# Schedule tuning: chunk start times in the gated-linear-attention phase, placement of the small-constant setup, and the weight-split setting for the second attention head

A Trainium2 kernel in Tile, reviewed for correctness before it was run.

## The reference

~~~python
import math
import jax, jax.numpy as jnp
from jax import lax
import numpy as np
D_MODEL = 1024
BATCH = 1
SEQ = 1024
DEPTH = 2
DEC_BATCH = 8
DEC_SEQ = 8
PAST_LEN = 512
PAGE_SIZE = 128
H_A = 8
DH_A = 64
DV_A = 2 * DH_A
W_A = H_A * DV_A
G_B = 8
CHUNK_B = 128
W_B = D_MODEL
CG_B = W_B // G_B
H_C = 4
DK_C = D_MODEL // 2 // H_C
DV_C = D_MODEL // H_C
W_C = H_C * DV_C
GATE_RANK = 16
GLA_TAU = 16.0
GLA_CHUNK = 64
N_BUCKETS = 32
MAX_DISTANCE = 128
Q_BLOCK = 128
EPS = 1e-6
N_EVEN = (DEPTH + 1) // 2
N_ODD = DEPTH // 2
IN0 = 2 * H_A * 2 * DH_A + 2 * W_A + 3 * W_B
IN1 = 2 * H_C * DK_C + 2 * W_C + GATE_RANK
kernel_name = 'hybrid_diffattn_sgmlp_gla_step'
def rms_norm(x, g):
    xf = x.astype(jnp.float32)
    y = xf * lax.rsqrt(jnp.mean(xf * xf, axis=-1, keepdims=True) + EPS)
    return (y * g.astype(jnp.float32)).astype(x.dtype)
def layer_norm(x, g, b):
    xf = x.astype(jnp.float32)
    xc = xf - jnp.mean(xf, axis=-1, keepdims=True)
    y = xc * lax.rsqrt(jnp.mean(xc * xc, axis=-1, keepdims=True) + EPS)
    return (y * g.astype(jnp.float32) + b.astype(jnp.float32)).astype(x.dtype)
def t5_bucket(dist):
    n = jnp.maximum(dist, 0)
    max_exact = N_BUCKETS // 2
    nf = jnp.maximum(n, 1).astype(jnp.float32)
    large = max_exact + (jnp.log(nf / max_exact) / math.log(MAX_DISTANCE / max_exact)
                         * (N_BUCKETS - max_exact)).astype(jnp.int32)
    large = jnp.minimum(large, N_BUCKETS - 1)
    return jnp.where(n < max_exact, n, large)
def diff_attn_block(q, k, v, q_pos, k_pos, rel_bias, lam):
    s = jnp.einsum('bqhcd,bkhcd->bhcqk', q, k).astype(jnp.float32)
    bias = rel_bias[t5_bucket(q_pos[:, None] - k_pos[None, :])]
    s = s + jnp.transpose(bias, (2, 0, 1)).astype(jnp.float32)[None, :, None]
    causal = k_pos[None, :] <= q_pos[:, None]
    s = jnp.where(causal, s, -jnp.inf)
    p = jax.nn.softmax(s, axis=-1)
    a = p[:, :, 0] - lam * p[:, :, 1]
    return jnp.einsum('bhqk,bkhe->bqhe', a.astype(v.dtype), v)
def diff_attention(q, k, v, q_pos, k_pos, rel_bias, lam):
    b, lq = q.shape[0], q.shape[1]
    if lq <= Q_BLOCK:
        return diff_attn_block(q, k, v, q_pos, k_pos, rel_bias, lam)
    nb = -(-lq // Q_BLOCK)
    pad = nb * Q_BLOCK - lq
    qp = jnp.pad(q, ((0, 0), (0, pad), (0, 0), (0, 0), (0, 0)))
    pp = jnp.pad(q_pos, (0, pad), mode='edge')
    qb = jnp.moveaxis(qp.reshape(b, nb, Q_BLOCK, *q.shape[2:]), 1, 0)
    pb = pp.reshape(nb, Q_BLOCK)
    ob = lax.map(lambda blk: diff_attn_block(blk[0], k, v, blk[1], k_pos, rel_bias, lam), (qb, pb))
    o = jnp.moveaxis(ob, 0, 1).reshape(b, nb * Q_BLOCK, *ob.shape[3:])
    return o[:, :lq]
def chunk_spatial(v, sp_w, sp_b):
    b, l, g, cg = v.shape
    nc = -(-l // CHUNK_B)
    vp = jnp.pad(v, ((0, 0), (0, nc * CHUNK_B - l), (0, 0), (0, 0)))
    vc = vp.reshape(b, nc, CHUNK_B, g, cg)
    w = sp_w * jnp.tril(jnp.ones((CHUNK_B, CHUNK_B), sp_w.dtype))
    out = jnp.einsum('gts,bcsge->bctge', w, vc) + jnp.transpose(sp_b)[None, None, :, :, None]
    return out.reshape(b, nc * CHUNK_B, g, cg)[:, :l]
def gla_chunked(q, k, v, log_a, s0):
    b, l, h, dk = q.shape
    dv = v.shape[-1]
    c = min(GLA_CHUNK, l)
    nc = -(-l // c)
    pad = nc * c - l
    def prep(t):
        t = jnp.pad(t.astype(jnp.float32), ((0, 0), (0, pad), (0, 0), (0, 0)))
        return jnp.moveaxis(t.reshape(b, nc, c, h, t.shape[-1]), 1, 0)
    qc, kc, vc, ac = prep(q), prep(k), prep(v), prep(log_a)
    tri = jnp.tril(jnp.ones((c, c), bool))[None, :, :, None, None]
    def step(s, inp):
        qi, ki, vi, ai = inp
        bc = jnp.cumsum(ai, axis=1)
        o_inter = jnp.einsum('bthk,bhkv->bthv', qi * jnp.exp(bc), s)
        diff = bc[:, :, None] - bc[:, None, :]
        decay = jnp.exp(jnp.where(tri, diff, -jnp.inf))
        att = jnp.einsum('bthk,btshk,bshk->bhts', qi, decay, ki)
        o_intra = jnp.einsum('bhts,bshv->bthv', att, vi)
        b_last = bc[:, -1]
        s_new = jnp.exp(b_last)[..., None] * s + jnp.einsum(
            'bshk,bshv->bhkv', ki * jnp.exp(b_last[:, None] - bc), vi)
        return s_new, o_inter + o_intra
    s_fin, oc = lax.scan(step, s0.astype(jnp.float32), (qc, kc, vc, ac))
    o = jnp.moveaxis(oc, 0, 1).reshape(b, nc * c, h, dv)[:, :l]
    return o, s_fin
def even_layer(x, k_past, v_past, offset, rel_bias, lam_init, norm_g, w_in, q_g, k_g, lam_p,
               sub_g, ln_g, ln_b, sp_w, sp_b, w_out):
    b, l, _ = x.shape
    hq = H_A * 2 * DH_A
    z = rms_norm(x, norm_g) @ w_in
    cuts = np.cumsum([hq, hq, W_A, W_A, W_B, W_B]).tolist()
    zq, zk, zv, ga, zu, zvb, gb = jnp.split(z, cuts, axis=-1)
    q = rms_norm(zq.reshape(b, l, H_A, 2, DH_A), q_g) * (DH_A ** -0.5)
    k = rms_norm(zk.reshape(b, l, H_A, 2, DH_A), k_g)
    v = zv.reshape(b, l, H_A, DV_A)
    if k_past is None:
        k_all, v_all = k, v
    else:
        k_all = jnp.concatenate([k_past.astype(k.dtype), k], axis=1)
        v_all = jnp.concatenate([v_past.astype(v.dtype), v], axis=1)
    q_pos = offset + jnp.arange(l, dtype=jnp.int32)
    k_pos = jnp.arange(k_all.shape[1], dtype=jnp.int32)
    lf = lam_p.astype(jnp.float32)
    lam = jnp.exp(jnp.sum(lf[0] * lf[1])) - jnp.exp(jnp.sum(lf[2] * lf[3])) + lam_init
    o = diff_attention(q, k_all, v_all, q_pos, k_pos, rel_bias, lam)
    o = rms_norm(o, sub_g) * (1.0 - lam_init)
    o_a = o.reshape(b, l, W_A) * jax.nn.silu(ga)
    u = jax.nn.gelu(zu, approximate=False)
    vb = layer_norm(jax.nn.gelu(zvb, approximate=False), ln_g, ln_b)
    mixed = chunk_spatial(vb.reshape(b, l, G_B, CG_B), sp_w, sp_b).reshape(b, l, W_B)
    o_b = u * mixed * jax.nn.silu(gb)
    y = x + jnp.concatenate([o_a, o_b], axis=-1) @ w_out
    return y, k, v, vb
def odd_layer(x, s0, norm_g, w_in, w_gate, b_gate, o_g, w_out):
    b, l, _ = x.shape
    hk = H_C * DK_C
    z = rms_norm(x, norm_g) @ w_in
    zq, zk, zv, g, za = jnp.split(z, [hk, 2 * hk, 2 * hk + W_C, 2 * hk + 2 * W_C], axis=-1)
    q = zq.reshape(b, l, H_C, DK_C) * (DK_C ** -0.5)
    k = zk.reshape(b, l, H_C, DK_C)
    v = zv.reshape(b, l, H_C, DV_C)
    log_a = jax.nn.log_sigmoid((za @ w_gate + b_gate).astype(jnp.float32)) / GLA_TAU
    o, s = gla_chunked(q, k, v, log_a.reshape(b, l, H_C, DK_C), s0)
    o = rms_norm(o.astype(x.dtype), o_g).reshape(b, l, W_C) * jax.nn.silu(g)
    y = x + o @ w_out
    return y, s
def setup_inputs(seed: int = 0) -> dict:
    key = jax.random.key(seed)
    ks = jax.random.split(key, 32)
    f = jnp.float32
    n_pages = PAST_LEN // PAGE_SIZE
    used = DEC_BATCH * n_pages
    n_pool = used + max(1, used // 4)
    def nrm(k, shape, s):
        return jax.random.normal(k, shape, f) * s
    page_table = jax.random.permutation(ks[5], n_pool)[:used].reshape(DEC_BATCH, n_pages).astype(jnp.int32)
    return {
        'x_prompt': nrm(ks[0], (BATCH, SEQ, D_MODEL), 1.0),
        'x_sample': nrm(ks[1], (DEC_BATCH, DEC_SEQ, D_MODEL), 1.0),
        'cache_k': nrm(ks[2], (N_EVEN, n_pool, PAGE_SIZE, H_A, 2, DH_A), 1.0),
        'cache_v': nrm(ks[3], (N_EVEN, n_pool, PAGE_SIZE, H_A, DV_A), 1.0),
        'state_gla': nrm(ks[4], (N_ODD, DEC_BATCH, H_C, DK_C, DV_C), 1.0),
        'page_table': page_table,
        'rel_bias': nrm(ks[6], (N_BUCKETS, H_A), 0.2),
        'norm0_g': 1.0 + nrm(ks[7], (N_EVEN, D_MODEL), 0.05),
        'w_in0': nrm(ks[8], (N_EVEN, D_MODEL, IN0), D_MODEL ** -0.5),
        'q_norm_g': 1.0 + nrm(ks[9], (N_EVEN, 2, DH_A), 0.05),
        'k_norm_g': 1.0 + nrm(ks[10], (N_EVEN, 2, DH_A), 0.05),
        'lam': nrm(ks[11], (N_EVEN, 4, DH_A), 0.1),
        'subln_g': 1.0 + nrm(ks[12], (N_EVEN, DV_A), 0.05),
        'ln_v_g': 1.0 + nrm(ks[13], (N_EVEN, W_B), 0.05),
        'ln_v_b': nrm(ks[14], (N_EVEN, W_B), 0.02),
        'spatial_w': nrm(ks[15], (N_EVEN, G_B, CHUNK_B, CHUNK_B), CHUNK_B ** -0.5),
        'spatial_b': 1.0 + nrm(ks[16], (N_EVEN, G_B, CHUNK_B), 0.02),
        'w_out0': nrm(ks[17], (N_EVEN, W_A + W_B, D_MODEL), (W_A + W_B) ** -0.5),
        'norm1_g': 1.0 + nrm(ks[18], (N_ODD, D_MODEL), 0.05),
        'w_in1': nrm(ks[19], (N_ODD, D_MODEL, IN1), D_MODEL ** -0.5),
        'w_gate': nrm(ks[20], (N_ODD, GATE_RANK, H_C * DK_C), GATE_RANK ** -0.5),
        'b_gate': nrm(ks[21], (N_ODD, H_C * DK_C), 0.1),
        'gla_norm_g': 1.0 + nrm(ks[22], (N_ODD, DV_C), 0.05),
        'w_out1': nrm(ks[23], (N_ODD, W_C, D_MODEL), W_C ** -0.5),
    }
def reference(x_prompt, x_sample, cache_k, cache_v, state_gla, page_table, rel_bias, norm0_g, w_in0,
              q_norm_g, k_norm_g, lam, subln_g, ln_v_g, ln_v_b, spatial_w, spatial_b, w_out0,
              norm1_g, w_in1, w_gate, b_gate, gla_norm_g, w_out1):
    xp, xs = x_prompt, x_sample
    db = xs.shape[0]
    past_len = page_table.shape[1] * cache_k.shape[2]
    kp_l, vp_l, ks_l, vs_l, vb_l, sp_l, ss_l = [], [], [], [], [], [], []
    for layer in range(DEPTH):
        j = layer // 2
        if layer % 2 == 0:
            lam_init = 0.8 - 0.6 * math.exp(-0.3 * layer)
            wts = (norm0_g[j], w_in0[j], q_norm_g[j], k_norm_g[j], lam[j], subln_g[j],
                   ln_v_g[j], ln_v_b[j], spatial_w[j], spatial_b[j], w_out0[j])
            xp, k_new, v_new, _ = even_layer(xp, None, None, 0, rel_bias, lam_init, *wts)
            k_past = cache_k[j, page_table].reshape(db, past_len, H_A, 2, DH_A)
            v_past = cache_v[j, page_table].reshape(db, past_len, H_A, DV_A)
            xs, k_s, v_s, vb_s = even_layer(xs, k_past, v_past, past_len, rel_bias, lam_init, *wts)
            kp_l.append(k_new)
            vp_l.append(v_new)
            ks_l.append(k_s)
            vs_l.append(v_s)
            vb_l.append(vb_s)
        else:
            wts = (norm1_g[j], w_in1[j], w_gate[j], b_gate[j], gla_norm_g[j], w_out1[j])
            s0 = jnp.zeros((xp.shape[0], H_C, DK_C, DV_C), jnp.float32)
            xp, s_p = odd_layer(xp, s0, *wts)
            xs, s_s = odd_layer(xs, state_gla[j], *wts)
            sp_l.append(s_p.astype(state_gla.dtype))
            ss_l.append(s_s.astype(state_gla.dtype))
    k_prompt = jnp.stack(kp_l)
    v_prompt = jnp.stack(vp_l)
    k_sample = jnp.stack(ks_l)
    v_sample = jnp.stack(vs_l)
    vb_sample = jnp.stack(vb_l)
    gla_prompt = jnp.stack(sp_l)
    gla_sample = jnp.stack(ss_l)
    return (xp, xs, k_prompt, v_prompt, k_sample, v_sample, vb_sample, gla_prompt, gla_sample)
_drawn_inputs = setup_inputs
def setup_inputs(seed=0):
    import zlib
    import numpy as np
    out = dict(_drawn_inputs(seed))
    spreads = {}
    factors = {'subln_g': 2.919, 'ln_v_b': 2.879, 'spatial_b': 7.395, 'gla_norm_g': 5.323}
    for name, (base, spread) in spreads.items():
        noise = np.random.default_rng([zlib.crc32(name.encode()), seed]).standard_normal(out[name].shape)
        drawn = base * np.exp(spread * noise) if base else spread * noise
        out[name] = __import__('jax').numpy.asarray(drawn.astype(out[name].dtype))
    for name, factor in factors.items():
        out[name] = (out[name] * factor).astype(out[name].dtype)
    return out
~~~

## The kernel before

This version passed the check below.

Parts that the change does not touch are left out, as marked.

~~~python
import math
from contextlib import ExitStack
import numpy as np
import concourse.bass as bass
import concourse.tile as tile
from concourse import mybir
from concourse._compat import with_exitstack
F32 = mybir.dt.float32
F32R = mybir.dt.float32r
I32 = mybir.dt.int32
AF = mybir.ActivationFunctionType
ALU = mybir.AluOpType
AX = mybir.AxisListType
PSUM = bass.MemoryType.PSUM
DRAM = bass.MemoryType.DRAM
D = 1024
SEQ = 1024
NS = 64
T = SEQ + NS
NT = 9
P = 128
KT = D // P
H = 8
DH = 64
NB = 8
NPG = 4
HC = 4
EPS = 1e-6
BIG = -1.0e30
LAM_INIT = 0.8 - 0.6 * math.exp(-0.3 * 0)
TAU = 16.0
CH = ((0, 384), (384, 384), (768, 320))
NPRE = 9
PRM = {'ktc': 'a', 'ev': 'p', 'ekm': 'p', 'qem': 'd', 'gm': 2, 'wp': (3, 6), 'at': 'a', 'LQ': 2, 'LS': 5, 'LA': 6, 'L2': 8, 'LO': 12, 'on': 'a', 'oT': 'a', 'qk4': 'p', 'kh': 'd', 'vt': 'a', 'qkc': 'a', 'sq': 'p', 'kg': 'p', 'at0': 'a', 'at1': 'a', 'qh': 'd', 'onm': 'd', 'TS': True, 'p0': 2, 'p1': 2, 'qkb': 3, 'qhb': 2, 'ksb': 3, 'lpq': 2, 'qd': 'a', 'vb': 16, 'atb': 2, 'onb': 4}
ON = (0, 3, 6)
QB = 3
QE = 2
OA = (0, 1, 8, 2, 3, 4, 5, 6, 7)
OO = (0, 1, 2, 3, 8, 4, 5, 6, 7)
TA = (1, 6, 11, 16, 21, 24, 31, 36, 41)
SA = 5
LG = 1
PB = 7
DO = (0, 0, 1, 1, 1, 3, 1, 1, 1)
TB = (35, 45, 49, 58, 67, 74, 82, 88)
TO = 49
T8 = 54
W0 = 37
W1 = 46
S8 = 3
LAG = (10, 7, 5, 3)
ML = 2
NU = 6
HG = 4
TK = (1, 3, 5, 6)
VL = 3
NW = 22
KW = 4
LEVELS = (64, 32, 16, 8, 4, 2, 1)
def rows(i):
    return P if i < NT - 1 else NS
def ap_of(a, off, dims):
    return bass.AP(a.tensor, a.offset + off, dims)
def backwards(a):
    (step, n), head = a.ap[-1], [list(e) for e in a.ap[:-1]]
    return bass.AP(a.tensor, a.offset + step * (n - 1), head + [[-step, n]])
@with_exitstack
def hybrid_step(
    ctx: ExitStack, tc: tile.TileContext,
    x_prompt, x_sample, cache_k, cache_v, state_gla, page_table, rel_bias, norm0_g, w_in0,
    q_norm_g, k_norm_g, lam, subln_g, ln_v_g, ln_v_b, spatial_w, spatial_b, w_out0,
    norm1_g, w_in1, w_gate, b_gate, gla_norm_g, w_out1,
    c_f32, c_onehot, c_lev,
    y_prompt, y_sample, k_prompt, v_prompt, k_sample, v_sample, vb_sample, gla_prompt, gla_sample,
):
    nc = tc.nc
    pe, act, dve, pool = nc.tensor, nc.scalar, nc.vector, nc.gpsimd
    G = {'a': act, 'd': dve, 'p': pool}
    def cpy(e, o, i_, scale=None):
        if e == 'a':
            act.activation(o, i_, AF.Copy, scale=scale) if scale is not None else act.copy(o, i_)
        elif scale is not None:
            G[e].tensor_scalar_mul(o, i_, scale)
        else:
            G[e].tensor_copy(o, i_)
    def f32(a):
        return a.bitcast(F32)
    def x_rows(i):
        if i < NT - 1:
            return x_prompt[0, i * P:(i + 1) * P, :]
        return x_sample.rearrange("b t d -> (b t) d")
    dram = ctx.enter_context(tc.tile_pool(name="dram", bufs=1, space=DRAM))
    oT_d = dram.tile([2 * KT, P, T], F32, name="oT_d")
    bias_d = dram.tile([H, 384], F32, name="bias_d")
    vb_d = dram.tile([T + NS, D], F32, name="vb_d")
    vbn_d = dram.tile([NS, D], F32, name="vbn_d")
    os_d = dram.tile([H - HG, P, NS], F32, name="os_d")
    v_d = dram.tile([T, D], F32, name="v_d")
    g_d = dram.tile([T, D], F32, name="g_d")
    y_d = dram.tile([T, D], F32, name="y_d")
    b_d = [dram.tile([P, HC * P], F32, name=f"b_d{i}") for i in range(NT)]
    qk_d = dram.tile([2 * HC, P, T], F32, name="qk_d")
    cp = ctx.enter_context(tc.tile_pool(name="cp", bufs=1))
    def const(shape, name, dt=F32):
        return cp.tile(shape, dt, name=name)
# ... lines 106 to 139 left out
    pw = lW.enter_context(tc.tile_pool(name="pw", bufs=1))
    WW = 384
    def load_w(w, row0, colsets, name, lo_pool=2):
# ... lines 143 to 147 left out
        for c, k0 in enumerate(range(0, KT, kstep)):
            nk = min(kstep, KT - k0)
            raw = pw.tile([P, nk, width], F32, tag="wr", name=f"{name}r{k0}", bufs=4)
            hi = pw.tile([P, nk, width], F32R, tag="wh", name=f"{name}h{k0}", bufs=9)
            lo = pw.tile([P, nk, width], F32R, tag="wl", name=f"{name}l{k0}", bufs=9)
# ... lines 153 to 166 left out
    if True:
        lm = l0.enter_context(ExitStack())
        mid = lm.enter_context(tc.tile_pool(name="mid", bufs=1, side="right"))
        qbd = mid.tile([P, H, NB, 2, 2, 8], F32, name="qbd")
        pool.memset(qbd, 0.0)
        ksT = mid.tile([P, H, NS], F32, name="ksT")
        vsm = mid.tile([NS, H, P], F32, name="vsm")
        biasS = mid.tile([P, 136], F32, name="biasS")
        px = l0.enter_context(tc.tile_pool(name="px", bufs=1))
        xh = [px.tile([P, KT, c[1]], F32R, tag=f"ch{n}", name=f"xh{n}") for n, c in enumerate(CH)]
        xl = [px.tile([P, KT, c[1]], F32R, tag=f"cl{n}", name=f"xl{n}") for n, c in enumerate(CH)]
        xs = px.tile([P, KT, P], F32R, tag="ys", name="xs")
# ... lines 179 to 186 left out
        def bias_setup(pp, ps, tb):
            rel = pp.tile([33, H], F32, name="rel", bufs=1)
            r31 = pp.tile([32, H], F32, name="r31", bufs=1)
            oh = pp.tile([33, 384], F32, tag="on", name="oh", bufs=PRM["onb"])
# ... lines 191 to 195 left out
            bps = ps.tile([P, 512], F32, tag="t", name="bps", bufs=3)
            pe.matmul(bps[:H, :384], rel, oh, start=True, stop=True)
            bsb = pp.tile([H, 384], F32, tag="on", name="bsb", bufs=PRM["onb"])
# ... lines 199 to 205 left out
        g2s = mid.tile([P, HG, NS], F32, name="g2s")
        du = [(h, n) for h in range(H) for n in range(len(CH))]
        Wg = {}
        def load_gate(h):
            if h < H and h not in Wg:
                Wg[h] = load_w(w_in0, 0, [(3 * D + h * P, P)], f"wg{h}")
        def gate_a(h, n, new):
            load_gate(h)
# ... lines 214 to 230 left out
        with ExitStack() as p1:
            pa = p1.enter_context(tc.tile_pool(name="pa", bufs=2))
            ps = p1.enter_context(tc.tile_pool(name="ps1", bufs=2, space=PSUM))
            tb = pa.tile([P, H, 256], F32, name="tb", bufs=1)
            gbc = pa.tile([P, D], F32, tag="oT", name="gbc", bufs=1)
# ... lines 236 to 241 left out
            def small_consts():
# ... lines 243 to 245 left out
                lamt = pa.tile([P, 4, DH], F32, tag="p0", name="lamt", bufs=PRM["p0"])
                nc.sync.dma_start(lamt, lam.rearrange("o f d -> o (f d)").broadcast_to([P, 4 * DH]).rearrange("p (f d) -> p f d", f=4))
                nc.sync.dma_start(n1g, norm1_g.rearrange("o (k p) -> p (o k)", p=P))
                lamp = pa.tile([P, 2, DH], F32, tag="p0", name="lamp", bufs=PRM["p0"])
# ... lines 250 to 258 left out
            def xprep(i):
                r = rows(i)
                xt = pa.tile([P, D], F32, tag="xt", name=f"xt{i}", bufs=2)
# ... lines 262 to 265 left out
                xn = pa.tile([P, D], F32, tag="at", name=f"xn{i}", bufs=PRM["atb"])
                ss = pa.tile([P, 1], F32, tag="ss0", name=f"ss0_{i}")
                act.activation(xn[:r], xt[:r], AF.Square, accum_out=ss[:r])
                rs = pa.tile([P, 1], F32, tag="rs0", name=f"rs0_{i}")
                rsqrt(rs[:r], ss[:r], 1, 1.0 / D)
                dve.scalar_tensor_tensor(xn[:r], xt[:r], rs[:r], gbc[:r], ALU.mult, ALU.mult)
                for half in range(2):
                    tp = ps.tile([P, 512], F32, tag="t", name=f"xtp{i}_{half}", bufs=3)
# ... lines 274 to 285 left out
            def qkv_tile(h, i, W):
                mp = ps.tile([P, 512], F32, tag="mm", name=f"qkv{h}_{i}", bufs=1)
# ... lines 288 to 290 left out
                st = pa.tile([P, 384], F32, tag="st", name=f"st{h}", bufs=1)
                sx = pa.tile([NS, 384], F32, tag="sx", name=f"sx{h}", bufs=1)
# ... lines 293 to 295 left out
            def qkv_post(h, i, mp, sx=None):
# ... lines 297 to 299 left out
                qk = pa.tile([P, 256], F32, tag="qk", name=f"qk{h}_{i}", bufs=PRM["qkb"])
                cpy(PRM['qkc'], qk[:r], mp[:r, :256])
                sq = pa.tile([P, 256], F32, tag="sq", name=f"sq{h}_{i}", bufs=1)
                act.activation(sq[:r], mp[:r, :256], AF.Square) if PRM['sq'] == 'a' else G[PRM['sq']].tensor_tensor(sq[:r], qk[:r], qk[:r], ALU.mult)
                s4 = pa.tile([P, 4], F32, tag="s4", name=f"s4{h}_{i}")
# ... lines 305 to 309 left out
                if i < NT - 1:
                    vt = pa.tile([P, P], F32, tag="v", name=f"v{h}_{i}", bufs=PRM["vb"])
# ... lines 312 to 324 left out
            def qk_trans(h, i, qk):
                r = rows(i)
                tp = ps.tile([P, 512], F32, tag="t", name=f"qkt{h}_{i}", bufs=3)
# ... lines 328 to 336 left out
                qs = pa.tile([P, 2, 2, P], F32R, tag="qs", name=f"qs{h}_{i}", bufs=PRM["qhb"])
                if i % KW == 0:
                    kts[h, i // KW] = pa.tile([P, 2, KW * P], F32R, tag="ks", name=f"ks{h}_{i}", bufs=PRM["ksb"])
# ... lines 340 to 349 left out
            def scores(h, i, qs):
                n = (i + 1) * P
                if i < 4:
                    st = ps.tile([P, 2, 512], F32, tag="s", name=f"s{h}_{i}")
                    sc = [st[:, 0, :], st[:, 1, :]]
                else:
                    sc = [ps.tile([P, 1024], F32, tag="s", name=f"s{h}_{i}_{c}") for c in range(2)]
                for j in range(i // KW + 1):
                    k0 = KW * P * j
                    w = min(KW * P, n - k0)
                    for c in range(2):
                        for l in range(2):
                            pe.matmul(sc[c][:, k0:k0 + w], qs[:, c, l], kts[h, j][:, c, :w], start=(l == 0), stop=(l == 1))
                nm = pa.tile([P, 2], F32, tag="nm", name=f"nm{h}_{i}")
                ss = pa.tile([P, 2], F32, tag="ss", name=f"ss{h}_{i}")
                pt = []
                lo = max(0, n - 256)
                for c in range(2):
                    dve.tensor_tensor(sc[c][:, lo:n], sc[c][:, lo:n], backwards(tb[:, h, 0:n - lo]), ALU.add)
                    if i >= 4:
                        dve.tensor_reduce(nm[:, c:c + 1], sc[c][:, :n], axis=AX.X, op=ALU.max, negate=True)
                if i < 4:
                    dve.tensor_reduce(nm, st[:, :, :n], axis=AX.X, op=ALU.max, negate=True)
                for c in range(2):
                    pc = pa.tile([P, 1024], F32, tag="p0" if c == 0 else "p1", name=f"p{h}_{i}_{c}", bufs=PRM['p0'] if c == 0 else PRM['p1'])
                    act.activation(pc[:, :n], sc[c][:, :n], AF.Exp, bias=nm[:, c:c + 1], accum_out=ss[:, c:c + 1])
                    pt.append(pc)
                rr = pa.tile([P, 2], F32, tag="rr", name=f"rr{h}_{i}", bufs=4)
                fac = pa.tile([P, 1], F32, tag="fac", name=f"fac{h}_{i}")
                dve.reciprocal(rr, ss)
                dve.scalar_tensor_tensor(fac, ss[:, 0:1], neglam, rr[:, 1:2], ALU.mult, ALU.mult)
                dve.scalar_tensor_tensor(pt[0][:, :n], pt[1][:, :n], fac, pt[0][:, :n], ALU.mult, ALU.add)
                return pt[0], rr
            def av(h, i, p0, rr):
                at = pa.tile([P, 1024], F32, tag="at", name=f"at{h}_{i}", bufs=PRM["atb"])
                for g in range(0, i + 1, 4):
                    m = min(4, i + 1 - g)
                    tp = ps.tile([P, 512], F32, tag="t", name=f"atp{h}_{i}_{g}", bufs=3)
                    for j in range(m):
                        pe.transpose(tp[:, j * P:(j + 1) * P], p0[:, (g + j) * P:(g + j + 1) * P], ident)
                    cpy(PRM['at1' if g else 'at0'], at[:, g * P:(g + m) * P], tp[:, :m * P])
                return at, rr
            def av2(h, i, at, rr):
                op = ps.tile([P, 512], F32, tag="t", name=f"o{h}_{i}", bufs=3)
                for j in range(i + 1):
                    pe.matmul(op[:, :P], at[:, j * P:(j + 1) * P], vts[h, j], start=(j == 0), stop=(j == i))
                on = pa.tile([P, P], F32, tag="on", name=f"on{h}_{i}", bufs=PRM["onb"])
                sq = pa.tile([P, P], F32, tag="osq", name=f"osq{h}_{i}", bufs=1)
                ms = pa.tile([P, 1], F32, tag="ms", name=f"ms{h}_{i}")
                cpy(PRM['on'], on, op[:, :P], rr[:, 0:1])
                act.activation(sq, op[:, :P], AF.Square, scale=rr[:, 0:1], accum_out=ms)
                rsqrt(ms, ms, 1, 1.0 / P)
                cpy(PRM['onm'], on, on, ms)
                return on
            def otrans(h, i, on, oT):
                tp = ps.tile([P, 512], F32, tag="t", name=f"otp{h}_{i}", bufs=3)
                pe.transpose(tp[:, :P], on, ident)
                cpy(PRM['oT'], oT[:, i * P:(i + 1) * P], tp[:, :P], sg)
                if i == NT - 2:
                    nc.sync.dma_start(oT_d[h][:, :SEQ], oT)
            Ws, oTs, st_ = {}, {}, {}
            def load_head(h):
                Ws[h] = load_w(w_in0, 0, [(s * D + h * P, P) for s in range(3)], f"wq{h}", PRM['lpq'] if h else 4)
            wp = ps.tile([P, 512], F32, tag="t", name="wp", bufs=3)
            for _ in range(NW):
                pe.matmul(wp[:, :P], ones, ones, start=True, stop=True)
            xprep(0)
            load_head(0)
            xprep(1)
            small_consts()
            xprep(2)
            xprep(3)
            units = [(h, i) for h in range(H) for i in range(NT)]
            def stage(s, lag, fn):
                if 0 <= s - lag < len(units):
                    u = units[s - lag]
                    if u in st_:
                        r = fn(*u, *st_.pop(u))
                        if r is not None:
                            st_[u] = r if isinstance(r, tuple) else (r,)
            def otr(h, i, on):
                if h not in oTs:
                    oTs[h] = pa.tile([P, SEQ], F32, tag="oT", name=f"oT{h}", bufs=1)
                otrans(h, i, on, oTs[h])
            def gate_tiles(h, n):
                return (ps.tile([P, 512], F32, tag="t", name=f"ga{h}_{n}", bufs=3) if (h * 3 + n) % 2 == 0 else
                        ps.tile([P, 512], F32, tag="mm", name=f"ga{h}_{n}", bufs=1),
                        pa.tile([P, D], F32, tag="xt", name=f"oTr{h}_{n}", bufs=2),
                        pa.tile([P, D], F32, tag="p1", name=f"g2_{h}_{n}", bufs=PRM["p1"]))
            for s in range(len(units) + max(8, PRM['LO'] + 1)):
                if s == len(units) - 2:
                    load_gate(0)
                stage(s, PRM['LO'], otr)
                stage(s, PRM['L2'], av2)
                stage(s, PRM['LA'], av)
                stage(s, PRM['LS'], scores)
                stage(s, PRM['LQ'], qk_trans)
                if 0 <= s - 1 < len(units) and units[s - 1][1] == NT - 1:
                    stage(s, 1, qkv_post)
                if 1 <= s <= NT - 4:
                    xprep(s + 3)
                if s == 1:
                    bias_setup(pa, ps, tb)
                if 20 <= s < 20 + H:
                    bias_sample(tb, s - 20)
                if s < len(units):
                    h, i = units[s]
                    if i == 3 and h + 1 < H:
                        load_head(h + 1)
                    st_[h, i] = qkv_tile(h, i, Ws[h])
                elif s - len(units) < NPRE:
                    gate_a(*du[s - len(units)], gate_tiles)
        with ExitStack() as p15:
            pb = p15.enter_context(tc.tile_pool(name="pg", bufs=1, reuse_waits="tile"))
            psb = p15.enter_context(tc.tile_pool(name="ps15", bufs=1, space=PSUM, reuse_waits="tile"))
            ptt = pb.tile([1, NB * NPG], I32, name="ptt")
            nc.sync.dma_start(ptt, page_table.rearrange("b n -> (b n)")[None, :])
            osT = pb.tile([P, H, NB, 8], F32, name="osT")
            kps, vps, kTs, pps, ats, ops = {}, {}, {}, {}, {}, {}
            def pages(b, g):
                kp = pb.tile([P, D], F32, tag="kp", name=f"kp{b}_{g}", bufs=2)
                n = b * NPG + g
                reg = nc.sync.value_load(ptt[0:1, n:n + 1], min_val=0, max_val=cache_k.shape[1] - 1)
                nc.sync.dma_start(kp, cache_k[0, bass.ds(reg, 1)].rearrange("o t h c d -> (o t) (h c d)"))
                kps[b, g] = kp
            def vpages(b, g):
                vp = pb.tile([P, D], F32, tag="vp", name=f"vp{b}_{g}", bufs=6)
                n = b * NPG + g
                reg = nc.sync.value_load(ptt[0:1, n:n + 1], min_val=0, max_val=cache_k.shape[1] - 1)
                nc.sync.dma_start(vp, cache_v[0, bass.ds(reg, 1)].rearrange("o t h d -> (o t) (h d)"))
                vps[b, g] = vp
            def key_trans(b, g):
                kp = kps.pop((b, g))
                if g == 0:
                    kTs[b] = [pb.tile([P, 4, 512], F32, tag="kT", name=f"kT{b}_{hh}", bufs=3) for hh in range(2)]
                for hh in range(2):
                    tp = psb.tile([P, 512], F32, tag="kt", name=f"ktp{b}_{g}_{hh}", bufs=2)
                    for q in range(4):
                        h = hh * 4 + q
                        pe.transpose(tp[:, q * P:(q + 1) * P], kp[:, h * P:(h + 1) * P], ident)
                    (act.copy if hh else dve.tensor_copy)(kTs[b][hh][:, :, g * P:(g + 1) * P], tp.rearrange("p (h k) -> p h k", h=4))
            def soft(b):
                kT = kTs.pop(b)
                st = psb.tile([P, 1024], F32, tag="ss", name=f"ssc{b}", bufs=1)
                for cols in (slice(0, 512), slice(512, 520)):
                    for hh in range(2):
                        for g in range(4):
                            h = hh * 4 + g
                            rhs = kT[hh][:, g, :] if cols.start == 0 else ksT[:, h, b * 8:(b + 1) * 8]
                            pe.matmul(st[g * 32:(g + 1) * 32, cols], qbd[:, h, b].rearrange("p x c q -> p (x c q)"), rhs,
                                      start=(hh == 0), stop=(hh == 1))
                vn = pb.tile([8, D], F32, tag="vn", name=f"vn{b}", bufs=1)
                nc.scalar.dma_start(vn, vsm[b * 8:(b + 1) * 8].rearrange("p h d -> p (h d)"))
                vps[b, NPG] = vn
                dve.tensor_tensor(st[:, 384:520], st[:, 384:520], backwards(biasS), ALU.add)
                nm = pb.tile([P, 1], F32, tag="snm", name=f"snm{b}", bufs=2)
                ss = pb.tile([P, 1], F32, tag="sss", name=f"sss{b}", bufs=2)
                dve.tensor_reduce(nm, st[:, :520], axis=AX.X, op=ALU.max, negate=True)
                pp = pb.tile([P, 520], F32, tag="spp", name=f"spp{b}", bufs=2)
                act.activation(pp, st[:, :520], AF.Exp, bias=nm, accum_out=ss)
                dve.reciprocal(ss, ss)
                dve.tensor_tensor(ss, ss, csgn, ALU.mult)
                cmb = pb.tile([P, P], F32, tag="cmb", name=f"cmb{b}", bufs=2)
                dve.tensor_scalar_mul(cmb, comb0, ss)
                pps[b] = (pp, cmb)
            def att_t(b):
                pp, cmb = pps.pop(b)
                at = pb.tile([P, 5, P], F32, tag="sat", name=f"sat{b}", bufs=2)
                an = psb.tile([P, 512], F32, tag="m2", name=f"an{b}", bufs=1)
                pe.matmul(an[:8, :P], pp[:, 512:520], cmb, start=True, stop=True)
                dve.tensor_copy(at[:8, 4, :], an[:8, :P])
                ap = psb.tile([P, 512], F32, tag="m", name=f"ap{b}", bufs=1)
# ... lines 522 to 525 left out
            def av_s(b):
                at = ats.pop(b)
                op = psb.tile([P, 512], F32, tag="m2", name=f"sop{b}", bufs=1)
# ... lines 529 to 533 left out
                on = pb.tile([P, 256], F32, tag="son", name=f"son{b}", bufs=1)
                sq = pb.tile([P, P], F32, tag="ssq", name=f"ssq{b}", bufs=1)
                ms = pb.tile([P, 2], F32, tag="sms", name=f"sms{b}", bufs=2)
# ... lines 537 to 542 left out
            def out_t(b):
                on = ops.pop(b)
                tp = psb.tile([P, 512], F32, tag="m", name=f"sot{b}", bufs=1)
# ... lines 546 to 558 left out
            def load_vb(c):
                if c < 4 and c not in wv:
                    wv[c] = load_w(w_in0, 0, [(5 * D + c * 256, 256)], f"wv{c}")
            vst = pb.tile([P, NT - 1, 4, 6], F32, name="vst")
            def vb_unit(c, i):
                load_vb(c)
                mp = psb.tile([P, 512], F32, tag="mm", name=f"zv{c}_{i}", bufs=2)
                dense_tok(mp, 256, i, wv[c])
                zs = pb.tile([P, 256], F32, tag="zs", name=f"zs{c}_{i}", bufs=2)
# ... lines 568 to 583 left out
            def gate_tiles(h, n):
                return (psb.tile([P, 512], F32, tag="mm", name=f"ga{h}_{n}", bufs=2),
                        pb.tile([P, 384], F32, tag="oT", name=f"oTr{h}_{n}", bufs=2),
                        pb.tile([P, 384], F32, tag="g2", name=f"g2_{h}_{n}", bufs=1))
# ... lines 588 to 608 left out
        pr = lR.enter_context(tc.tile_pool(name="pr", bufs=2, side="right", reuse_waits="tile"))
        def load_o(half, n, q):
            c0, cw = CH[n]
            raw = pr.tile([P, 2, cw], F32, tag="raw", name=f"or{half}_{n}_{q}")
# ... lines 613 to 616 left out
        ps2 = l0.enter_context(tc.tile_pool(name="ps2", bufs=1, space=PSUM, reuse_waits="tile"))
        with ExitStack() as p2:
            pb = p2.enter_context(tc.tile_pool(name="pb", bufs=1, reuse_waits="tile"))
            lnc = [pb.tile([P, KT], F32, name=f"lnc{q}") for q in range(2)]
# ... lines 621 to 623 left out
            def load_vs(g):
                if g < KT and g not in vss:
                    vs = vss[g] = pb.tile([P, NT, P], F32, tag="vs", name=f"vs{g}", bufs=2)
                    nc.sync.dma_start(vs[:, :NT - 1, :], vb_d[0:SEQ, g * P:(g + 1) * P].rearrange("(i p) d -> p i d", p=P))
                    nc.sync.dma_start(vs[:NS, NT - 1, :], vbn_d[:, g * P:(g + 1) * P])
            wT = px.tile([P, H, P], F32, tag="ys", name="wT")
            sbc = pb.tile([P, H, P], F32, name="sbc")
            bd = pb.tile([NS, H, NS], F32, name="bd")
            wn = pb.tile([P, H, P], F32, tag="ob", name="wn", bufs=1)
# ... lines 633 to 636 left out
            def mix_t():
                for hh in range(2):
                    tp = ps2.tile([P, 512], F32, tag="t", name=f"wtp{hh}", bufs=2)
# ... lines 640 to 642 left out
            def mix_sum():
                for hh in range(2):
                    tp = ps2.tile([P, 512], F32, tag="t", name=f"wsp{hh}", bufs=2)
# ... lines 646 to 649 left out
            def mix_bd():
                bs = pb.tile([NS, H, 8], F32, tag="th", name="bs", bufs=2)
# ... lines 652 to 658 left out
            def vb_last():
                r = NS
                vt = pb.tile([P, D], F32, tag="vs", name="vbn", bufs=2)
                vx = pb.tile([P, D], F32, tag="ob", name="vx", bufs=1)
# ... lines 663 to 666 left out
                bst = pb.tile([P, 2, 6], F32, tag="bst", name="bst", bufs=1)
                mv = pb.tile([P, 2], F32, tag="mv", name="mv", bufs=1)
# ... lines 669 to 674 left out
                lnt = [pb.tile([P, D], F32, tag="vs", name=f"ln{q}", bufs=2) for q in range(2)]
                vs = pb.tile([P, D], F32, tag="ob", name="vsout", bufs=1)
# ... lines 677 to 686 left out
            def b_mix(g, n, u):
                c0, cw = CH[n]
                if g not in obs:
                    obs[g] = pb.tile([P, T], F32, tag="ob", name=f"ob{g}", bufs=1)
                ob = obs[g]
                mx = ps2.tile([P, 512], F32, tag="t", name=f"mx{g}_{n}", bufs=2)
# ... lines 693 to 695 left out
                mxs = pb.tile([P, 384], F32, tag="mxs", name=f"mxs{g}_{n}", bufs=2)
# ... lines 697 to 708 left out
            XW = CH[0][1]
            tx = {}
            def temp(name):
                return pb.tile([P, XW], F32, tag="tt", name=name, bufs=3)
# ... lines 713 to 719 left out
            def tok_sums(k):
                if k == 0:
                    for m in (1, 2, 4):
                        tx[m] = [pb.tile([P, 4, XW], F32R, name=f"t{m}{q}") for q in "hl"]
# ... lines 724 to 727 left out
                c, e = temp(f"tc{k}"), pb.tile([P, XW], F32, tag="mxs", name=f"te{k}", bufs=2)
# ... lines 729 to 742 left out
            def load_g(g):
                if g >= KT or g in gs_:
                    return
                n = w_in0.shape[2]
                c0, cs = 4 * D + g * P, 2 * D
                gs = gs_[g] = []
                for k in range(4):
                    gt = pb.tile([P, 8, P], F32, tag="G", name=f"G{g}_{k}", bufs=4)
                    for x in range(2):
                        nc.sync.dma_start(gt[:, 3 * x:3 * x + 2, :],
                                          ap_of(w_in0[0], k * P * n + c0 + x * cs, [[n, P], [4 * P * n, 2], [1, P]]))
                    gs.append(gt)
            def split_g(g):
# ... lines 756 to 764 left out
                for a, e in ((0, 3), (3, 6), (6, 8)):
                    for k in range(4):
                        hi = pw.tile([P, e - a, P], F32R, tag="wh", name=f"gh{g}_{a}_{k}", bufs=9)
                        lo = pw.tile([P, e - a, P], F32R, tag="wl", name=f"gl{g}_{a}_{k}", bufs=9)
# ... lines 769 to 777 left out
            def quad(g, t):
# ... lines 779 to 783 left out
                ps_ = [pw.tile([P, XW], F32, tag="wr", name=f"p{q}_{g}", bufs=4) for q in "ab"]
# ... lines 785 to 787 left out
                def prod(name, ws, xs_, w=XW):
                    o = ps2.tile([P, 512], F32, tag="mm", name=f"{name}{g}", bufs=6)
# ... lines 790 to 809 left out
            def b_quad(g):
                u = [pb.tile([P, XW], F32, tag="u", name=f"u{n}_{g}", bufs=NU) for n in range(3)]
                for r, n, v in quad(g, u):
# ... lines 813 to 816 left out
                    th = pb.tile([P, XW], F32, tag="th", name=f"th{n}_{g}", bufs=2)
# ... lines 818 to 821 left out
            def gate_tiles(h, n):
                return (ps2.tile([P, 512], F32, tag="mm", name=f"ga{h}_{n}", bufs=6),
                        pb.tile([P, XW], F32, tag="u", name=f"oTr{h}_{n}", bufs=NU),
                        pb.tile([P, XW], F32, tag="th", name=f"g2_{h}_{n}", bufs=2))
# ... lines 826 to 863 left out
    pY = lY.enter_context(tc.tile_pool(name="pY", bufs=1, side="right", reuse_waits="tile"))
    def ybig(dt, name):
        return pY.tile([P, T], dt, tag="y", name=name, bufs=2 * KT + 2)
    yh, yl = [None] * KT, [None] * KT
    rst1 = cp.tile([P, NT], F32, name="rst1")
    with ExitStack() as p3:
        pc = p3.enter_context(tc.tile_pool(name="pc", bufs=1, reuse_waits="tile"))
        yp, xrs, wo, os_ = [None] * KT, {}, {}, {}
        accs = []
        def load_wo(half, j):
            if j < KT and (half, j) not in wo:
                wo[half, j] = load_w(w_out0, half * D, [(j * P, P)], f"wo{half}_{j}", 0)
        def split_o(half, n):
            c0, cw = CH[n]
            oh = px.tile([P, KT, cw], F32R, tag=f"ch{n}", name=f"oh{half}_{n}")
            ol = px.tile([P, KT, cw], F32R, tag=f"cl{n}", name=f"ol{half}_{n}")
# ... lines 880 to 883 left out
        def dense(half, j, n):
# ... lines 885 to 888 left out
            mp = ps2.tile([P, 512], F32, tag="mm", name=f"yo{half}_{j}_{n}", bufs=6)
            mm3(mp[:, :cw], [(wh[k], wl[k], oh[:, k, :], ol[:, k, :]) for k in range(KT)])
            if half == 0:
                if j not in xrs:
                    xr = xrs[j] = pc.tile([P, NT, P], F32, tag="xr", name=f"xr{j}", bufs=2)
# ... lines 894 to 896 left out
                tp = ps2.tile([P, 512], F32, tag="t", name=f"xrt{j}_{n}", bufs=2)
# ... lines 898 to 903 left out
        def finish(j):
# ... lines 905 to 909 left out
            ys = px.tile([P, NT, P], F32, tag="ys", name=f"ys{j}")
            for n, (c0, cw) in enumerate(CH):
                tp = ps2.tile([P, 512], F32, tag="t", name=f"yt{j}_{n}", bufs=2)
# ... lines 913 to 924 left out
            elif j < KT - 1:
                sq = pr.tile([P, T], F32, tag="raw", name=f"ysq{j}")
                pool.tensor_tensor(sq, yp[j], yp[j], ALU.mult)
                pool.tensor_tensor(accs[0], accs[0], sq, ALU.add)
            else:
                sq = pr.tile([P, T], F32, tag="raw", name=f"ysq{j}")
# ... lines 931 to 953 left out
    rsh = cp.tile([P, NT], F32, name="rsh")
    with ExitStack() as p4:
        pd = p4.enter_context(tc.tile_pool(name="pd", bufs=1, reuse_waits="tile"))
        psd = p4.enter_context(tc.tile_pool(name="ps4", bufs=1, space=PSUM, reuse_waits="tile"))
        def ytile(t, k, i):
            return t[k][:, i * P:i * P + rows(i)]
        CW = 344
        def new(shape, tag, name, bufs, dt=F32):
            return pd.tile(shape, dt, tag=tag, name=name, bufs=bufs)
        zaT = pd.tile([80, T], F32R, tag="ol", name="zaT", bufs=1)
        z3 = [pd.tile([P, 256], F32R, tag="on", name=f"z3_{q}", bufs=HC)[:, :80] for q in range(HC)]
# ... lines 965 to 967 left out
        def load_vg(c):
            return load_w(w_in1, 0, [(D + c * CW, CW)], f"w1v{c}")
        pend, done, held = [], set(), []
        ys8 = pd.tile([P, KT, P], F32R, tag="yr", name="ys8", bufs=2)
# ... lines 972 to 979 left out
        def vg_unit(c, i, W):
            wh, wl = W
            wide = c == 5 and i % 3
            if (c, i) == (5, 1):
                sp = psd.tile([P, 512], F32, tag="x", name="ssp", bufs=4)
            mp = psd.tile([P, 512], F32, tag="x" if wide else "mm", name=f"vg{c}_{i}", bufs=4 if wide else 2)
# ... lines 986 to 1000 left out
            if i == NT - 1:
                st = pd.tile([P, CW], F32, tag="qb", name=f"vst{c}", bufs=2)
                sx = pd.tile([P, CW], F32, tag="qb", name=f"vsx{c}", bufs=2)
# ... lines 1004 to 1013 left out
        def vg_post(c, i, mp, sx=None):
# ... lines 1015 to 1017 left out
            if sx is None:
                st = pd.tile([P, CW], F32, tag="kt", name=f"vgs{c}_{i}", bufs=2)
# ... lines 1020 to 1040 left out
        def z_trans():
            i, r, z = zq.pop(0)
            tp = psd.tile([P, 512], F32, tag="x", name=f"zat{i}", bufs=4)
            pe.transpose(tp[:80, :r], f32(z[:r]), ident[:r, :r])
            dve.tensor_copy(zaT[:, i * P:i * P + r], tp[:80, :r])
        def scan_setup():
            gsc = pd.tile([P, 2, 512], F32, tag="oh", name="gsc", bufs=1)
# ... lines 1048 to 1054 left out
            bg = pd.tile([P, HC], F32, name="bg")
# ... lines 1056 to 1059 left out
            scs = pd.tile([P, HC * NS], F32, name="scs")
# ... lines 1061 to 1063 left out
        def gate_scan(items):
            t1 = pd.tile([P, 2, HC * P], F32, tag="S", name=f"la1_{items[0]}", bufs=3)
            t2 = pd.tile([P, 2, HC * P], F32, tag="S", name=f"la2_{items[0]}", bufs=3)
            n, w = len(items), HC * rows(items[0])
            r, c0 = rows(items[0]), items[0] * P
            for hh in range(2):
                tp = psd.tile([P, 512], F32, tag="x", name=f"lap{items[0]}_{hh}", bufs=4)
# ... lines 1071 to 1092 left out
        for n, (c0, cw) in enumerate(CH):
            tp = psd.tile([P, 512], F32, tag="x", name=f"rbp{n}", bufs=4)
            for q in range(3):
                i = n * 3 + q
                rb = pd.tile([P, P], F32, tag="k", name=f"rb1_{i}", bufs=2)
# ... lines 1098 to 1101 left out
        for h in range(HC):
            wh, wl = load_w(w_in1, 0, [(h * P, P), (512 + h * P, P)], f"w1q{h}")
            for n, (c0, cw) in enumerate(CH):
                for s in range(2):
                    mp = psd.tile([P, 512], F32, tag="x" if s else "mm", name=f"qk1_{h}_{n}_{s}", bufs=4 if s else 2)
                    mm3(mp[:, :cw], [(wh[k][:, s * P:(s + 1) * P], wl[k][:, s * P:(s + 1) * P],
                                      yh[k][:, c0:c0 + cw], yl[k][:, c0:c0 + cw]) for k in range(KT)])
                    st = pd.tile([P, 384], F32, tag="kt", name=f"qks{h}_{n}_{s}", bufs=2)
# ... lines 1110 to 1127 left out
        gng = pd.tile([P, 2], F32, name="gng")
        nc.sync.dma_start(gng, gla_norm_g.rearrange("o (k p) -> p (o k)", p=P))
        dve.tensor_scalar_mul(gng, gng, 0.5)
        lev = pd.tile([P, len(LEVELS), 64], I32, name="lev")
# ... lines 1132 to 1153 left out
        def base_mm(i):
# ... lines 1155 to 1158 left out
            for hh in range(2):
                lp = psd.tile([P, 512], F32, tag="x", name=f"lb{i}_{hh}", bufs=4)
# ... lines 1161 to 1185 left out
        def lev_mm(i, li):
# ... lines 1187 to 1191 left out
            lp = psd.tile([P, 512], F32, tag="x", name=f"lp{i}_{li}", bufs=4)
# ... lines 1193 to 1205 left out
        def chunk_pre(i):
# ... lines 1207 to 1209 left out
            it.vt = pr.tile([P, D], F32, tag="raw", name=f"vt{i}")
# ... lines 1211 to 1215 left out
            L = 8 if it.smp else P
# ... lines 1217 to 1237 left out
        def chunk_kt(i):
# ... lines 1239 to 1243 left out
            tp = psd.tile([P, 512], F32, tag="x", name=f"ktp{i}", bufs=4)
# ... lines 1245 to 1248 left out
        def smp_stack(it):
            pw1 = w1p[0]
            it.k3, it.v3 = [], []
            it.qm = [pw.tile([P, NB, 32], F32, tag="wr", name=f"qm{h}", bufs=4) for h in range(HC)]
# ... lines 1253 to 1258 left out
            tp = psd.tile([P, 512], F32, tag="x", name="rsp", bufs=4)
# ... lines 1260 to 1264 left out
            for half in range(2):
                tp = psd.tile([P, 512], F32, tag="x", name=f"k3p{half}", bufs=4)
# ... lines 1267 to 1274 left out
                raw = pw1.tile([P, D], F32, tag="v3r", name=f"v3r{half}", bufs=1)
# ... lines 1276 to 1278 left out
                v3 = pw1.tile([P, D], F32R, name=f"v3_{half}")
# ... lines 1280 to 1283 left out
        def chunk_mm(i, h):
# ... lines 1285 to 1288 left out
            if h == 0:
                it.op = psd.tile([P, D], F32, tag="o", name=f"op{i}", bufs=1)
# ... lines 1291 to 1294 left out
            up = psd.tile([P, 512], F32, tag="x", name=f"up{i}_{h}", bufs=4)
# ... lines 1296 to 1305 left out
        def smp_mm(i, s):
# ... lines 1307 to 1309 left out
            if s == 0:
                it.op = psd.tile([P, 512], F32, tag="x", name=f"op{i}", bufs=4)
# ... lines 1312 to 1321 left out
            for hh in range(2):
                up = psd.tile([P, 512], F32, tag="x", name=f"ups{s}_{hh}", bufs=4)
# ... lines 1324 to 1333 left out
        def norm(i):
            it = its[i]
            r, n = (P, 2) if it.smp else (it.r, HC)
            it.on = [new([P, 256], "on", f"on{i}_{h}", HC) if i in ON else pw.tile([P, 256], F32, tag="wl", name=f"on{i}_{h}", bufs=9)
# ... lines 1338 to 1354 left out
        def split_w1(k):
            if k == 0:
                lY.close()
                w1p[0] = p4.enter_context(tc.tile_pool(name="pw1", bufs=1, side="right", reuse_waits="tile"))
            a, b = w1p[0].tile([P, D], F32R, name=f"w1h{k}"), w1p[0].tile([P, D], F32R, name=f"w1l{k}")
# ... lines 1360 to 1362 left out
        def out_pre(i):
# ... lines 1364 to 1366 left out
            for h, on in enumerate(it.on):
                gt = pw.tile([P, 256], F32, tag="wh", name=f"gt{i}_{h}", bufs=9)
# ... lines 1369 to 1382 left out
        def out_t(i, hh):
            it = its[i]
            r = it.r
            tp = psd.tile([P, 512], F32, tag="x", name=f"o1t{i}_{hh}", bufs=4)
# ... lines 1387 to 1402 left out
        def out_mm(i, part):
# ... lines 1404 to 1407 left out
            if kq == 0:
                it.mp = psd.tile([P, 512], F32, tag="mm", name=f"o1_{i}_{nh}", bufs=2)
# ... lines 1410 to 1434 left out
        W = [None]
# ... lines 1436 to 1439 left out
        NV = 5 * NT
# ... lines 1441 to 1443 left out
        for n, i in enumerate(OA):
            t0 = TA[n]
            put(max(t0 - 2, 0), 5, pre, i)
            put(t0, 4, base_prep, i)
# ... lines 1448 to 1511 left out
_INS = ["x_prompt", "x_sample", "cache_k", "cache_v", "state_gla", "page_table", "rel_bias", "norm0_g", "w_in0",
        "q_norm_g", "k_norm_g", "lam", "subln_g", "ln_v_g", "ln_v_b", "spatial_w", "spatial_b", "w_out0",
        "norm1_g", "w_in1", "w_gate", "b_gate", "gla_norm_g", "w_out1"]
_OUTS = [(1, SEQ, D), (NB, 8, D), (1, 1, SEQ, H, 2, DH), (1, 1, SEQ, H, P), (1, NB, 8, H, 2, DH), (1, NB, 8, H, P),
         (1, NB, 8, D), (1, 1, HC, P, 256), (1, NB, HC, P, 256)]
def kernel(**inputs):
# ... lines 1518 to 1523 left out
    for name, a in given.items():
        arrays[f"in_{name}"] = a
        args.append(nc.dram_tensor(f"in_{name}", a.shape, mybir.dt.from_np(a.dtype), kind="ExternalInput").ap())
    for i, shape in enumerate(_OUTS):
        args.append(nc.dram_tensor(f"out_{i}", shape, F32, kind="ExternalOutput").ap())
# ... lines 1529 to 1533 left out
~~~

## The change

The edit shortens the pipeline without changing any arithmetic. Five of the later intra-chunk preparations in the second layer start a few steps earlier through `TA`. The setup of small constants (lambda, norm gains) moves behind the first QKV tile, so that the first weights and activations are not queued behind it. The second head's weight load also gets its own `lo_pool` value, to rebalance the high/low split between engines.

~~~diff
--- before.py
+++ after.py
@@ -36,9 +36,9 @@
 QB = 3
 QE = 2
 OA = (0, 1, 8, 2, 3, 4, 5, 6, 7)
 OO = (0, 1, 2, 3, 8, 4, 5, 6, 7)
-TA = (1, 6, 11, 16, 21, 24, 31, 36, 41)
+TA = (1, 6, 11, 16, 20, 23, 29, 33, 38)
 SA = 5
 LG = 1
 PB = 7
 DO = (0, 0, 1, 1, 1, 3, 1, 1, 1)
@@ -408,16 +408,15 @@
                 if i == NT - 2:
                     nc.sync.dma_start(oT_d[h][:, :SEQ], oT)
             Ws, oTs, st_ = {}, {}, {}
             def load_head(h):
-                Ws[h] = load_w(w_in0, 0, [(s * D + h * P, P) for s in range(3)], f"wq{h}", PRM['lpq'] if h else 4)
+                Ws[h] = load_w(w_in0, 0, [(s * D + h * P, P) for s in range(3)], f"wq{h}", (PRM['lpq'], 1)[h == 1] if h else 4)
             wp = ps.tile([P, 512], F32, tag="t", name="wp", bufs=3)
             for _ in range(NW):
                 pe.matmul(wp[:, :P], ones, ones, start=True, stop=True)
             xprep(0)
             load_head(0)
             xprep(1)
-            small_consts()
             xprep(2)
             xprep(3)
             units = [(h, i) for h in range(H) for i in range(NT)]
             def stage(s, lag, fn):
@@ -456,8 +455,10 @@
                     h, i = units[s]
                     if i == 3 and h + 1 < H:
                         load_head(h + 1)
                     st_[h, i] = qkv_tile(h, i, Ws[h])
+                    if s == 0:
+                        small_consts()
                 elif s - len(units) < NPRE:
                     gate_a(*du[s - len(units)], gate_tiles)
         with ExitStack() as p15:
             pb = p15.enter_context(tc.tile_pool(name="pg", bufs=1, reuse_waits="tile"))
~~~

## The check

The check is the build for the chip, then a run in the instruction-level simulator with its race detector on. The run must end, and the outputs must be finite and agree with the reference within bounds. The ways it can end:

A. it passes
B. a data race: two accesses to the same memory (SBUF, PSUM or DRAM) that nothing orders, a PSUM bank conflict among them
C. a semaphore race: a wait that different increments can meet, or an increment or clear that is not ordered with a wait and can change what the wait sees
D. deadlock or hang: instructions wait on each other for ever, whether the build finds the cycle, the simulator stops, or the run times out
E. NaN or inf turns up in an output or on the way
F. wrong values: finite, but they differ from the reference by more than the check allows
G. a read of memory that was never written or still holds another tile's data, or an access out of bounds
H. the build refuses the kernel: no space, an operand or instruction that the hardware rules do not allow, or a check of the builder such as low-precision accumulation
I. the chip stops the program with an error

## The review, before the run

**Small constants, the place that deserves the least trust.** `small_consts()` used to run after `xprep(1)`. It now runs after `qkv_tile(0, 0, Ws[0])` in trip `s == 0`. Tile derives dependencies from program order, so any reader traced before this point would read unwritten bytes, which the simulator holds as NaN.

Going through the readers:
- `xprep(0)` and `xprep(1)` already preceded the call, so `xprep` needs nothing from it. `xprep(2)` and `xprep(3)` run the same code. `gbc` is allocated before the function, outside it.
- At `s == 0` no `stage` call has a unit. The smallest lag among those calls is the one for `qkv_post`, and it is guarded by `0 <= s - 1`.
- `qk_trans` first runs at `s = 2` (`LQ` 2), `scores` with `neglam` at `s = 5`, and `otrans` with `sg` at `s = 12`. `n1g` is loaded here for norm1, in the second layer. All come later.
- `bias_setup` runs at `s == 1`, after the new position.
- The exposed reader is `qkv_post(0, 0)`. `st_` must hand `qk` to `qk_trans`, and the staged `qkv_post` call fires only for `i == NT - 1`. For the other tiles the post step must therefore run inside `qkv_tile`, ahead of `small_consts`. It applies the token-major k gain (`'kg': 'p'`).

If that gain is loaded in the three hidden lines at the head of `small_consts`, tile (0,0) reads it before its write. If it is loaded beside `gbc`, in the six hidden lines before the function, the move is safe. The visible body loads only lambda and `norm1_g`, both needed late. Placing the call after the first tile, and not merely before the loop, fits a set of late constants. This is not fully closed.

**Slots of tag `p0`.** `lamt` and `lamp` take the two `p0` slots. The next `p0` tile is the `c == 0` `pc` in `scores` at `s = 5`, which still follows them in code order. Tile waits for the lambda reads before reuse, and `small_consts` needs nothing from `scores`. No cycle.

**`load_head`.** `(PRM['lpq'], 1)[h == 1] if h else 4` parses as 4 for head 0, 1 for head 1 and 2 for the others. Visible callers already pass 0, 2 and 4. Going by its name, the argument shares out the low-part work between engines. The `wr`, `wh` and `wl` tags and shapes do not depend on it in the visible lines. Both engines compute the same fp32 difference, so values should hold.

**`TA`.** The old starts are 1, 6, 11, 16, 21, 24, 31, 36, 41. The new ones are 1, 6, 11, 16, 20, 23, 29, 33, 38. The gaps go from 5,5,5,5,3,7,5,5 to 5,5,5,4,3,6,4,5. The smallest gap, 3, was already there, so overlap between neighbouring chunks is not new. Every start stays increasing, so the order in `OA` is kept. Chunk 8 keeps its start of 11 against `T8 = 54`.

Inputs come from earlier: the q/k loop over `HC` is traced before the step list, and the gate columns are the last column group of `w_in1`. `b_d` and `qk_d` are DRAM tiles that Tile tracks.

The risk is slots. Chunk 6 now starts at 33, ahead of `TB[0] = 35`, where it was 36. If a tile living from preparation to consumption has fewer than eight slots, chunk 6 waits for chunk 0. If its `x` PSUM tiles (four slots) were held meanwhile, the consumer could be blocked and the build would report a deadlock. Chunk 7 already started at 41, before `TB[1] = 45`, so preparation running ahead of consumption is established. An earlier start by three steps adds modest pressure.

**Races and semaphores.** No manual semaphore is touched in the diff, and Tile generates the waits from the new order. PSUM tags and bank use are unchanged.

**Space.** No shape or `bufs` value changes.

**Numerics.** No formula, dtype or accumulation order changes in the visible code.

Chances: A 0.73, B 0.03, C 0.01, D 0.08, E 0.03, F 0.03, G 0.06, H 0.02, I 0.01.

Forecast: A

## The result

The version read memory that it had not written, or went out of bounds.

~~~text
RuntimeError: Attempt to read data for sbuf tensor kg_116 (id: 25) accessed memory that's uninitialized
~~~

## The repair

A later version passed the same check. Against the failing version:

~~~diff
--- before.py
+++ after.py
@@ -412,18 +412,19 @@
                 Ws[h] = load_w(w_in0, 0, [(s * D + h * P, P) for s in range(3)], f"wq{h}", (PRM['lpq'], 1)[h == 1] if h else 4)
             wp = ps.tile([P, 512], F32, tag="t", name="wp", bufs=3)
             for _ in range(NW):
                 pe.matmul(wp[:, :P], ones, ones, start=True, stop=True)
             xprep(0)
             load_head(0)
             xprep(1)
             xprep(2)
             xprep(3)
+            small_consts()
             units = [(h, i) for h in range(H) for i in range(NT)]
             def stage(s, lag, fn):
                 if 0 <= s - lag < len(units):
                     u = units[s - lag]
                     if u in st_:
                         r = fn(*u, *st_.pop(u))
                         if r is not None:
                             st_[u] = r if isinstance(r, tuple) else (r,)
             def otr(h, i, on):
@@ -450,20 +451,18 @@
                 if s == 1:
                     bias_setup(pa, ps, tb)
                 if 20 <= s < 20 + H:
                     bias_sample(tb, s - 20)
                 if s < len(units):
                     h, i = units[s]
                     if i == 3 and h + 1 < H:
                         load_head(h + 1)
                     st_[h, i] = qkv_tile(h, i, Ws[h])
-                    if s == 0:
-                        small_consts()
                 elif s - len(units) < NPRE:
                     gate_a(*du[s - len(units)], gate_tiles)
         with ExitStack() as p15:
             pb = p15.enter_context(tc.tile_pool(name="pg", bufs=1, reuse_waits="tile"))
             psb = p15.enter_context(tc.tile_pool(name="ps15", bufs=1, space=PSUM, reuse_waits="tile"))
             ptt = pb.tile([1, NB * NPG], I32, name="ptt")
             nc.sync.dma_start(ptt, page_table.rearrange("b n -> (b n)")[None, :])
             osT = pb.tile([P, H, NB, 8], F32, name="osT")
             kps, vps, kTs, pps, ats, ops = {}, {}, {}, {}, {}, {}
~~~

## Which parts matter

Each of these was run through the same check:

- only the part of the repair at lines 421 to 421 (from `units = [(h, i) for h in range(H) for i in range(NT)]`) of the failing version: passed the check
- only the part of the repair at lines 459 to 460 (from `if s == 0:`) of the failing version: was refused by the build ("  line 1528, in kernel: with tile.TileContext(nc, schedule_with_timeline_sim=PRM["TS"]) as tc:")

## Why

**The fault.** The failing version drops the call `small_consts()` that stood between `xprep(1)` and `xprep(2)`. It puts the call at the end of trip `s == 0`, behind the first QKV tile:

`st_[h, i] = qkv_tile(h, i, Ws[h])`
`if s == 0:`
`    small_consts()`

The tool names the tensor: "Attempt to read data for sbuf tensor kg_116 (id: 25) accessed memory that's uninitialized". The lines that write and read `kg` are left out of the listing. Two things place them. The runs show that the position of the `small_consts()` call decides whether the read is good, so the call writes `kg`. The name and the `'kg': 'p'` entry in `PRM` suggest the key-norm gain.

**Order of events.**
1. `xprep(0)`, `load_head(0)` and `xprep(1)` to `xprep(3)` are traced, and none of them writes `kg`.
2. The loop starts with `s = 0`, so `h, i = 0, 0`. No `stage` call has a unit yet.
3. `qkv_tile(0, 0, Ws[0])` is traced. The loop stages `qkv_post` separately only when `units[s - 1][1] == NT - 1`, while `qk_trans(h, i, qk)` needs a finished `qk` two trips later. For `i = 0` the normalisation therefore has to run inside `qkv_tile`. It most likely reads `kg` in the omitted lines of `qkv_post`.
4. Only then does `small_consts()` write `kg`.

Tile takes dependencies from the order in which the code is traced. A read traced before the write makes the write wait for the read, and nothing makes the read wait for the write. Tile (0,0) therefore always reads `kg` unwritten. Every later tile follows the write.

**The repair.** It calls `small_consts()` after `xprep(3)`, before `units` and the loop, and deletes the call inside the loop. The runs of its parts separate the two:
- The added call alone, with the late call left in place, passed. This line is the cure. It puts the write ahead of the first reader in traced order and does not merely quiet the checker. The second call is then a redundant rewrite, and the outputs still agreed with the reference.
- The deletion alone was refused by the build. With no call left, `kg` and whatever else the function sets up are never written. The printed text is only a traceback line, `with tile.TileContext(nc, schedule_with_timeline_sim=PRM["TS"]) as tc:`, so the exact reason is not shown. Tiles that are read but never first written, and so never given a slot, would fit.

The deletion removes the duplicate work once the early call exists, and has no part in the cure.

**What has nothing to do with it.** The new `TA` values and the `lo_pool` of 1 for head 1 are untouched by the repair, and the repaired version passed with them.

**Not settled.** The runs do not show the statement that reads `kg`. They do not say whether other tensors set up by `small_consts` were also read too early, since the run stopped at the first report. A call placed directly before `qkv_tile` in trip 0 should work as well (not run).

## On a chip

Yes, by the code: nothing orders the write of `kg` before tile (0,0)'s read, so that tile would use whatever bytes were already in that SBUF space. If `kg` is the key gain, as its name suggests, head 0's first 128 prompt keys would in general come out wrong, and with them those rows of `k_prompt` and the attention of head 0's prompt queries after the first (the first sees a single key, whose softmax weight is 1 whatever the score), with no error raised. No chip run is shown.

## The review in hindsight

The review found the reader and the exact failure: `qkv_post` must run inside `qkv_tile` for tile (0,0), and if the gain is loaded in `small_consts`, "tile (0,0) reads it before its write". It then gave G only 0.06 and forecast A.

The step that went wrong is "Placing the call after the first tile, and not merely before the loop, fits a set of late constants." That takes the placement as evidence for its own correctness. The other support, "The visible body loads only lambda and `norm1_g`, both needed late", rested on the visible part of a function with gaps at both ends. The load of `kg` could not be seen in the code, so not finding it there is no error of the review, but the description of the change says that the function sets up "norm gains", in the plural.

The printed code still argued for caution. The previous version, which passed, had every write of the function ahead of the first QKV tile, and the change moved the function past the one reader that the review had named as exposed. The review had also noted that this reader uses a small per-channel constant, the kind of thing a function of that name holds. With the point "not fully closed", G deserved far more than D's 0.08. The rest held: `TA`, the `lo_pool` value and the `p0` slots were judged safe, and the version that passed keeps all three.

## What to carry to other kernels

When a setup call is moved later, list every tensor it writes and find the first traced reader of each, including readers inside helpers that run at once for some tiles and are staged for others. From the traced accesses, Tile makes a read wait for a write only if the write is traced first; where nothing wrote the bytes earlier, a read traced first uses unwritten bytes however soon the write follows. A constant used by the first trip of a software pipeline must be set up before its first reader in that trip, even if most of its neighbours in the same function are needed much later.
